# A change to a kernel

A Trainium2 kernel in Tile for eight cores. Each change is traced through the code before it is run; then its result is given, and at the end why.

## The reference

~~~python
import jax, jax.numpy as jnp
from jax import lax
import numpy as np
D_MODEL = 1024
BATCH = 1
SEQ = 512
DEPTH = 1
CHUNK = 64
Q_BLOCK = 2 * CHUNK
MIX_WIDTH = D_MODEL
POOL_WIDTH = MIX_WIDTH // 2
POOL_WINDOWS = (2, 4, 8, 16)
POOL_GROUP = POOL_WIDTH // len(POOL_WINDOWS)
ATTN_WIDTH = MIX_WIDTH - POOL_WIDTH
ATTN_HEADS = 8
HEAD_DIM = ATTN_WIDTH // ATTN_HEADS
IN_WIDTH = POOL_WIDTH + 3 * ATTN_WIDTH + ATTN_HEADS
PEER_HEADS = 8
PEER_KEYS = 128
PEER_EXPERTS = PEER_KEYS * PEER_KEYS
PEER_QUERY = 256
PEER_TOPK = 16
PEER_TOKEN_BLOCK = 128
EPS = 1e-6
kernel_name = "hybrid_pool_fox_peer_block"
def rms_norm(x, g):
    xf = x.astype(jnp.float32)
    y = xf * lax.rsqrt(jnp.mean(xf * xf, axis=-1, keepdims=True) + EPS)
    return (y * g.astype(jnp.float32)).astype(x.dtype)
def pool_mixer(p, w_pool, pool_scale):
    B, S, _ = p.shape
    pf = p.astype(jnp.float32)
    cs = jnp.cumsum(pf, axis=1)
    cs = jnp.concatenate([jnp.zeros_like(cs[:, :1]), cs], axis=1)
    t = jnp.arange(S)
    outs = []
    for gi, w in enumerate(POOL_WINDOWS):
        sl = slice(gi * POOL_GROUP, (gi + 1) * POOL_GROUP)
        start = jnp.maximum(t + 1 - w, 0)
        win_sum = cs[:, 1:, sl] - cs[:, start, sl]
        cnt = (t + 1 - start).astype(jnp.float32)[None, :, None]
        outs.append(win_sum / cnt - pf[:, :, sl])
    pooled = jnp.stack(outs, axis=2).astype(p.dtype)
    y = jnp.einsum('bsgc,gcd->bsgd', pooled, w_pool).reshape(B, S, POOL_WIDTH)
    return y * pool_scale
def forgetting_attention(q, k, v, log_f):
    B, S, H, Dh = q.shape
    F = jnp.cumsum(log_f, axis=1).transpose(0, 2, 1)
    scale = Dh ** -0.5
    outs = []
    for i in range(S // Q_BLOCK):
        q0 = i * Q_BLOCK
        kv_len = q0 + Q_BLOCK
        s = jnp.einsum('bqhd,bkhd->bhqk', q[:, q0:kv_len], k[:, :kv_len]).astype(jnp.float32) * scale
        s = s + F[:, :, q0:kv_len, None] - F[:, :, None, :kv_len]
        qpos = q0 + jnp.arange(Q_BLOCK)
        kpos = jnp.arange(kv_len)
        s = jnp.where(kpos[None, :] <= qpos[:, None], s, -jnp.inf)
        pr = jax.nn.softmax(s, axis=-1)
        outs.append(jnp.einsum('bhqk,bkhd->bqhd', pr.astype(v.dtype), v[:, :kv_len]))
    return jnp.concatenate(outs, axis=1)
def peer_ffn(h, w_query, sub_keys, expert_u, expert_v):
    B, S, D = h.shape
    T = B * S
    ht = h.reshape(T, D)
    q = (ht @ w_query).reshape(T, PEER_HEADS, 2, PEER_QUERY // 2)
    s1 = jnp.einsum('thc,kc->thk', q[:, :, 0], sub_keys[0]).astype(jnp.float32)
    s2 = jnp.einsum('thc,kc->thk', q[:, :, 1], sub_keys[1]).astype(jnp.float32)
    v1, i1 = lax.top_k(s1, PEER_TOPK)
    v2, i2 = lax.top_k(s2, PEER_TOPK)
    cand_s = (v1[..., :, None] + v2[..., None, :]).reshape(T, PEER_HEADS, PEER_TOPK * PEER_TOPK)
    cand_i = (i1[..., :, None] * PEER_KEYS + i2[..., None, :]).reshape(T, PEER_HEADS, PEER_TOPK * PEER_TOPK)
    top_s, top_pos = lax.top_k(cand_s, PEER_TOPK)
    expert_idx = jnp.take_along_axis(cand_i, top_pos, axis=-1)
    gates = jax.nn.softmax(top_s, axis=-1).astype(h.dtype)
    nb = T // PEER_TOKEN_BLOCK
    def block(args):
        xb, idx, g = args
        u = expert_u[idx]
        a = jax.nn.gelu(jnp.einsum('thkd,td->thk', u, xb), approximate=False)
        return jnp.einsum('thk,thkd->td', g * a, expert_v[idx])
    y = lax.map(block, (ht.reshape(nb, PEER_TOKEN_BLOCK, D),
                        expert_idx.reshape(nb, PEER_TOKEN_BLOCK, PEER_HEADS, PEER_TOPK),
                        gates.reshape(nb, PEER_TOKEN_BLOCK, PEER_HEADS, PEER_TOPK)))
    return y.reshape(B, S, D)
def setup_float32(seed: int = 0) -> dict:
    key = jax.random.key(0)
    ks = jax.random.split(key, 16)
    f32 = jnp.float32
    nrm = lambda k, shape, s: jax.random.normal(k, shape, f32) * s
    return {
        "x": jax.random.normal(ks[0], (BATCH, SEQ, D_MODEL), f32),
        "norm1_g": 1.0 + nrm(ks[1], (DEPTH, D_MODEL), 0.02),
        "w_in": nrm(ks[2], (DEPTH, D_MODEL, IN_WIDTH), D_MODEL ** -0.5),
        "b_forget": jax.random.uniform(ks[3], (DEPTH, ATTN_HEADS), f32, 1.0, 4.0),
        "q_norm_g": 1.0 + nrm(ks[4], (DEPTH, ATTN_HEADS, HEAD_DIM), 0.02),
        "k_norm_g": 1.0 + nrm(ks[5], (DEPTH, ATTN_HEADS, HEAD_DIM), 0.02),
        "w_pool": nrm(ks[6], (DEPTH, len(POOL_WINDOWS), POOL_GROUP, POOL_GROUP), POOL_GROUP ** -0.5),
        "pool_scale": 1.0 + nrm(ks[7], (DEPTH, POOL_WIDTH), 0.02),
        "w_out": nrm(ks[8], (DEPTH, MIX_WIDTH, D_MODEL), MIX_WIDTH ** -0.5),
        "norm2_g": 1.0 + nrm(ks[9], (DEPTH, D_MODEL), 0.02),
        "w_query": nrm(ks[10], (DEPTH, D_MODEL, PEER_HEADS * PEER_QUERY), D_MODEL ** -0.5),
        "peer_sub_keys": nrm(ks[11], (DEPTH, 2, PEER_KEYS, PEER_QUERY // 2), (PEER_QUERY // 2) ** -0.5),
        "expert_u": nrm(ks[12], (DEPTH, PEER_EXPERTS, D_MODEL), D_MODEL ** -0.5),
        "expert_v": nrm(ks[13], (DEPTH, PEER_EXPERTS, D_MODEL), PEER_HEADS ** -0.5),
    }
def reference_float32(x, norm1_g, w_in, b_forget, q_norm_g, k_norm_g, w_pool, pool_scale, w_out,
              norm2_g, w_query, peer_sub_keys, expert_u, expert_v):
    B, S, _ = x.shape
    for l in range(DEPTH):
        h = rms_norm(x, norm1_g[l])
        z = h @ w_in[l]
        o = POOL_WIDTH
        z_pool = z[..., :o]
        q = z[..., o:o + ATTN_WIDTH].reshape(B, S, ATTN_HEADS, HEAD_DIM)
        k = z[..., o + ATTN_WIDTH:o + 2 * ATTN_WIDTH].reshape(B, S, ATTN_HEADS, HEAD_DIM)
        v = z[..., o + 2 * ATTN_WIDTH:o + 3 * ATTN_WIDTH].reshape(B, S, ATTN_HEADS, HEAD_DIM)
        f_logit = z[..., o + 3 * ATTN_WIDTH:].astype(jnp.float32) + b_forget[l].astype(jnp.float32)
        log_f = jax.nn.log_sigmoid(f_logit)
        q = rms_norm(q, q_norm_g[l])
        k = rms_norm(k, k_norm_g[l])
        y_pool = pool_mixer(z_pool, w_pool[l], pool_scale[l])
        y_attn = forgetting_attention(q, k, v, log_f).reshape(B, S, ATTN_WIDTH)
        x = x + jnp.concatenate([y_pool, y_attn], axis=-1) @ w_out[l]
        x = x + peer_ffn(rms_norm(x, norm2_g[l]), w_query[l], peer_sub_keys[l], expert_u[l], expert_v[l])
    return x
_drawn_inputs = setup_float32
def setup_float32(seed=0):
    import zlib
    import numpy as np
    out = dict(_drawn_inputs(seed))
    spreads = {}
    factors = {'q_norm_g': 17.762, 'k_norm_g': 17.301, 'pool_scale': 8.341, 'norm2_g': 12.949}
    for name, (base, spread) in spreads.items():
        noise = np.random.default_rng([zlib.crc32(name.encode()), seed]).standard_normal(out[name].shape)
        drawn = base * np.exp(spread * noise) if base else spread * noise
        out[name] = __import__('jax').numpy.asarray(drawn.astype(out[name].dtype))
    for name, factor in factors.items():
        out[name] = (out[name] * factor).astype(out[name].dtype)
    return out
def setup_inputs():
    return {k: jnp.asarray(v).astype(jnp.bfloat16) for k, v in setup_float32(0).items()}
def reference(**inputs):
    out = reference_float32(**{k: v.astype(jnp.float32) for k, v in inputs.items()})
    return jax.tree.map(lambda v: v.astype(jnp.bfloat16), out)
~~~

## The kernel

This version passes the check below. Lines that stand in the diff are not repeated here, as marked.

~~~python
import numpy as np
import concourse.bass as bass
from concourse import mybir
from concourse.kernels.custom_comms.mesh import (
    tile_mesh_allgather_device,
    tile_mesh_alltoall_device,
)
BF = mybir.dt.bfloat16
F32 = mybir.dt.float32
U32 = mybir.dt.uint32
AF = mybir.ActivationFunctionType
OP = mybir.AluOpType
AX = mybir.AxisListType
ALL = ("core_a", "core_b", "hbm")
GROUPS = [list(range(8))]
EPS = 1e-6
NEG = -1e30
def input_shard_spec():
    return {
        "q_norm_g": (None, ALL, None),
        "k_norm_g": (None, ALL, None),
        "b_forget": (None, ALL),
        "w_pool": (None, ("core_a", "core_b"), None, "hbm"),
        "pool_scale": (None, ALL),
        "w_query": (None, None, ALL),
        "expert_u": (None, ALL, None),
        "expert_v": (None, ALL, None),
    }
def _bands():
    out = np.zeros((4, 128, 384), np.float32)
    s = np.arange(128)[:, None]
    t = np.arange(128)[None, :]
    for g, w in enumerate((2, 4, 8, 16)):
        inside = (s <= t) & (s > t - w)
        eye = (s == t).astype(np.float32)
        out[g, :, 0:128] = inside / np.float32(w) - eye
        out[g, :, 128:256] = inside / np.minimum(t + 1, w).astype(np.float32) - eye
        out[g, :, 256:384] = (s > t + 128 - w) / np.float32(w)
    return out
def kernel(tc, ins, outs):
    nc = tc.nc
    x, w_in = ins["x"][0], ins["w_in"][0]
    out = outs[0][0]
    band_dram = nc.inline_tensor(_bands(), name="bands_in")
    pid_s = nc.scalar.partition_id()
    with tc.sbuf_pool(name="keep", bufs=1) as keep:
# ... lines 47 to 53 stand in the diff
        wq = keep.tile([128, 8, 256], BF, name="wq")
        keysT = keep.tile([128, 2, 128], F32, name="keysT")
        h2own = keep.tile([128, 512], BF, name="h2own")
        h2all = keep.tile([128, 8, 512], BF, name="h2all")
        x2r = keep.tile([128, 4, 128], F32, name="x2r")
        io7 = keep.tile([128, 256], U32, name="io7")
        io8 = keep.tile([128, 256], U32, name="io8")
# ... lines 61 to 67 stand in the diff
            wvp = pa.tile([128, 8, 192], BF, name="wvp")
            wf = pa.tile([128, 8, 2], BF, name="wf")
            g1T = pa.tile([128, 8], BF, name="g1T")
            g1f = pa.tile([128, 8], F32, name="g1f")
            gq = pa.tile([64, 1], BF, name="gq")
            gk = pa.tile([64, 1], BF, name="gk")
            gqk = pa.tile([64, 1], F32, name="gqk")
            bfg = pa.tile([128, 1], BF, name="bfg")
            bff = pa.tile([128, 1], F32, name="bff")
            band = pa.tile([128, 384], F32, name="band")
            wp = pa.tile([128, 64], BF, name="wp")
            wpf = pa.tile([128, 64], F32, name="wpf")
            psc = pa.tile([128, 1], BF, name="psc")
# ... lines 81 to 87 stand in the diff
                )
            nc.gpsimd.dma_start(out=g1T[:], in_=ins["norm1_g"][0].rearrange("(k p) -> p k", p=128))
            wv = w_in.rearrange("(k p) c -> p k c", p=128)
            for c0, base in ((0, 512), (64, 1024)):
                nc.scalar.dma_start(
                    out=wi[:, :, c0 : c0 + 64], in_=wv[:, :, bass.ds(pid_s * 64 + base, 64)]
                )
            nc.scalar.dma_start(out=wf[:, :, 0:1], in_=wv[:, :, bass.ds(pid_s + 2048, 1)])
            nc.scalar.dma_start(out=wvp[:, :, 0:64], in_=wv[:, :, bass.ds(pid_s * 64 + 1536, 64)])
            nc.scalar.dma_start(out=wvp[:, :, 64:192], in_=wv[:, :, bass.ds((pid_s // 2) * 128, 128)])
            nc.scalar.dma_start(
                out=band[:], in_=band_dram[bass.ds(pid_s // 2, 1), :, :].rearrange("o p f -> (o p) f")
            )
            nc.gpsimd.memset(identf[:], 0.0)
            nc.gpsimd.affine_select(
                out=identf[:], in_=identf[:], compare_op=OP.not_equal, fill=1.0, base=0,
                pattern=[[-1, 128]], channel_multiplier=1,
            )
            nc.gpsimd.dma_start(out=bfg[:], in_=ins["b_forget"][0:1, :].broadcast_to([128, 1]))
            nc.gpsimd.dma_start(out=gq[:], in_=ins["q_norm_g"][0, 0].unsqueeze(1))
            nc.gpsimd.dma_start(out=gk[:], in_=ins["k_norm_g"][0, 0].unsqueeze(1))
# ... lines 109 to 115 stand in the diff
                out=cmaskb[:], in_=cmaskb[:], compare_op=OP.is_ge, fill=NEG, base=0,
                pattern=[[-1, 128]], channel_multiplier=1,
            )
            nc.gpsimd.dma_start(out=wp[:], in_=ins["w_pool"][0, 0])
# ... lines 120 to 139 stand in the diff
            qklo = pa.tile([128, 8, 128], BF, name="qklo")
            vphi = pa.tile([128, 8, 192], BF, name="vphi")
            fhi = pa.tile([128, 8, 2], BF, name="fhi")
            for k in range(8):
                nc.scalar.activation(qkhi[:, k, :], wi[:, k, :], AF.Copy, scale=g1f[:, k : k + 1])
                nc.vector.scalar_tensor_tensor(
# ... lines 146 to 158 stand in the diff
                    op0=OP.mult, op1=OP.mult, accum_out=ssx[:, j : j + 1],
                )
            nc.vector.tensor_scalar(out=me[:], in0=ssx[:], scalar1=EPS, scalar2=None, op0=OP.add)
            epsme = pa.tile([128, 4], F32, name="epsme")
# ... lines 163 to 172 stand in the diff
            )
# ... lines 174 to 179 stand in the diff
                zqk.append(z)
                for jj in range(2):
                    j = 2 * h + jj
                    for k in range(8):
# ... lines 184 to 206 stand in the diff
                nc.vector.tensor_reduce(
                    out=ssq[:].rearrange("p a s -> p (a s)"), in_=sqz[:], axis=AX.X, op=OP.add
                )
                nc.vector.scalar_tensor_tensor(
                    out=ssq[:], in0=ssq[:], scalar=1.0 / 64,
                    in1=epsme[:, 2 * h : 2 * h + 2].unsqueeze(2).broadcast_to([128, 2, 2]),
                    op0=OP.mult, op1=OP.add,
                )
# ... lines 215 to 288 stand in the diff
                nc.tensor.matmul(
                    s[:, 0:n], qTs[:, 128 * i : 128 * i + 128], kTs[:, 0:n], start=True, stop=False
                )
                nc.tensor.matmul(s[:, n - 128 : n], identb[:], cmaskb[:], start=False, stop=True)
                nm = pa.tile([128, 1], F32, name=f"nm{i}")
                sm = pa.tile([128, 1], F32, name=f"sm{i}")
                pe = pa.tile([128, 512], BF, name=f"pe{i}")
                nc.vector.tensor_reduce(out=nm[:], in_=s[:, 0:n], axis=AX.X, op=OP.max, negate=True)
                nc.scalar.activation(pe[:, 0:n], s[:, 0:n], AF.Exp, bias=nm[:], accum_out=sm[:])
                nc.vector.reciprocal(sm[:], sm[:])
# ... lines 299 to 315 stand in the diff
            for c0 in (256, 0):
                nc.scalar.activation(
                    yf[:, c0 : c0 + 256], y_ps[:, c0 : c0 + 256], AF.Copy, scale=pscf[:]
                )
            nc.scalar.copy(xoT[:], xT[:, :, bass.ds(pid_s * 64, 64)])
            for half in range(2):
                nc.sync.dma_start(
                    out=wo[64 * half : 64 * half + 64, :, :],
                    in_=ins["w_out"][0, 512 * half : 512 * half + 512, :].rearrange(
# ... lines 325 to 344 stand in the diff
                    nc.tensor.matmul(
                        x2p[:, m, :], wo[:, r, 128 * m : 128 * m + 128], Y[:, r, :],
                        start=(r == 0), stop=(r == 7),
                    )
            x2s = pa.tile([128, 64, 8], F32, name="x2s")
            xsq = pa.tile([128, 64, 8], BF, name="xsq")
            r2 = pa.tile([128, 64], F32, name="r2")
            xg = pa.tile([128, 8, 64], F32, name="xg")
            nc.vector.tensor_tensor(
                out=x2s[:].rearrange("p t c -> p c t"), in0=x2p[:], in1=xoT[:], op=OP.add
            )
            nc.scalar.activation(xsq[:], x2s[:], AF.Square)
            nc.vector.tensor_tensor(
# ... lines 358 to 364 stand in the diff
            nc.scalar.activation(r2[:], r2[:], AF.Exp, scale=-0.5)
            nc.vector.tensor_tensor(
                out=h2own[:].rearrange("p (k t) -> p k t", k=8), in0=xg[:],
                in1=r2[:].unsqueeze(1).broadcast_to([128, 8, 64]), op=OP.mult,
            )
# ... lines 370 to 400 stand in the diff
    ) as ps_mm, tc.psum_pool(name="ps_g", bufs=2) as ps_g, tc.psum_pool(
        name="ps_s", bufs=2
    ) as ps_s, tc.psum_pool(name="ps_o", bufs=1) as ps_o:
        qT = pc.tile([128, 2, 512], F32, name="qT")
        for s in range(2):
            qp = ps_mm.tile([128, 512], F32, name="qp", tag="mm")
            for k in range(8):
                nc.tensor.matmul(
                    qp[:].rearrange("p (r t) -> p r t", r=8), wq[:, k, 128 * s : 128 * s + 128],
                    h2all[:, :, 64 * k : 64 * k + 64], start=(k == 0), stop=(k == 7),
                )
            (nc.scalar.copy if s else nc.vector.tensor_copy)(
                qT[:, s, :].rearrange("p (j r i) -> p r j i", r=8, j=4),
                qp[:].rearrange("p (r j i) -> p r j i", r=8, j=4),
            )
        gall = []
        for j in range(4):
            sp = ps_s.tile([128, 512], F32, name="sp", tag="s")
            for s in range(2):
                nc.tensor.matmul(
                    sp[:, 128 * s : 128 * s + 128],
                    qT[:, s, 128 * j : 128 * j + 128],
                    keysT[:, s, :], start=True, stop=True,
                )
            se = pr.tile([128, 256], F32, name="se")
            nc.vector.scalar_tensor_tensor(
                out=se[:].bitcast(U32), in0=sp[:, 0:256].bitcast(U32), scalar=0xFFFFFF80, in1=io7[:],
                op0=OP.bitwise_and, op1=OP.bitwise_or,
            )
            v = pr.tile([128, 2, 16], F32, name="v")
            for s in range(2):
                nc.vector.max(out=v[:, s, 0:8], in_=se[:, 128 * s : 128 * s + 128])
            for s in range(2):
                nc.vector.match_replace(
                    out=se[:, 128 * s : 128 * s + 128], in_to_replace=v[:, s, 0:8],
                    in_values=se[:, 128 * s : 128 * s + 128], imm_value=-3.0e38,
                )
            for s in range(2):
                nc.vector.max(out=v[:, s, 8:16], in_=se[:, 128 * s : 128 * s + 128])
            cd = pr.tile([128, 16, 16], F32, name="cd")
            nc.vector.tensor_tensor(
                out=cd[:], in0=v[:, 0, :].unsqueeze(2).broadcast_to([128, 16, 16]),
                in1=v[:, 1, :].unsqueeze(1).broadcast_to([128, 16, 16]), op=OP.add,
            )
            cf = cd[:].rearrange("p a b -> p (a b)")
            nc.vector.scalar_tensor_tensor(
                out=cf.bitcast(U32), in0=cf.bitcast(U32), scalar=0xFFFFFF00, in1=io8[:],
                op0=OP.bitwise_and, op1=OP.bitwise_or,
            )
            iu = pr.tile([128, 2, 16], U32, name="iu")
            ib = pr.tile([128, 2, 16], BF, name="ib")
            nc.vector.tensor_scalar(
                out=iu[:], in0=v[:].bitcast(U32), scalar1=127, scalar2=None, op0=OP.bitwise_and
            )
            tp = pr.tile([128, 16], F32, name="tp")
            nc.vector.max(out=tp[:, 0:8], in_=cf)
            nc.vector.tensor_copy(ib[:], iu[:])
            nc.vector.match_replace(out=cf, in_to_replace=tp[:, 0:8], in_values=cf, imm_value=-3.0e38)
            nc.vector.max(out=tp[:, 8:16], in_=cf)
            pk = pr.tile([128, 3, 16], BF, name="pk")
            df = pr.tile([128, 16], F32, name="df")
            zz = pr.tile([128, 1], F32, name="zz")
            nc.vector.tensor_scalar(
                out=df[:], in0=tp[:], scalar1=tp[:, 0:1], scalar2=None, op0=OP.subtract
            )
            nc.scalar.activation(df[:], df[:], AF.Exp, accum_out=zz[:])
            pu = pr.tile([128, 2, 16], U32, name="pu")
            pb = pr.tile([128, 2, 16], BF, name="pb")
            nc.vector.tensor_scalar(
                out=pu[:, 0, :], in0=tp[:].bitcast(U32), scalar1=255, scalar2=4,
                op0=OP.bitwise_and, op1=OP.logical_shift_right,
            )
            nc.vector.tensor_scalar(
                out=pu[:, 1, :], in0=tp[:].bitcast(U32), scalar1=15, scalar2=None, op0=OP.bitwise_and
            )
            nc.vector.tensor_copy(pb[:], pu[:])
            nc.vector.reciprocal(zz[:], zz[:])
            oh = pr.tile([128, 2, 16, 16], BF, name="oh")
            for s in range(2):
                nc.vector.tensor_tensor(
                    out=oh[:, s], in0=pb[:, s, :].unsqueeze(1).broadcast_to([128, 16, 16]),
                    in1=ioa[:, s], op=OP.is_equal,
                )
            nc.vector.tensor_scalar(out=pk[:, 2, :], in0=df[:], scalar1=zz[:], scalar2=None, op0=OP.mult)
            for s in range(2):
                nc.vector.tensor_tensor(
                    out=oh[:, s], in0=oh[:, s], in1=ib[:, s, :].unsqueeze(2).broadcast_to([128, 16, 16]),
                    op=OP.mult,
                )
            with nc.allow_low_precision("integers below 128"):
                nc.vector.tensor_reduce(
                    out=pk[:, 0:2, :], in_=oh[:].rearrange("p s a k -> p s k a"), axis=AX.X, op=OP.add
                )
            tpp = ps_s.tile([128, 512], BF, name="tpp", tag="s")
            for m in range(3):
                nc.tensor.transpose(tpp[0:16, 128 * m : 128 * m + 128], pk[:, m, :], identb[:])
            snd = pr.tile([16, 8, 48], BF, name="snd")
            nc.vector.tensor_copy(
# ... lines 499 to 504 stand in the diff
                replica_groups=GROUPS, stream=f"s{j}",
            )
            o1 = pr.tile([128, 128, 16], BF, name="o1")
            o2 = pr.tile([128, 128, 16], BF, name="o2")
            for o, m in ((o1, 0), (o2, 1)):
                nc.vector.tensor_tensor(
                    out=o[:], in0=rcv[:, m, :].unsqueeze(1).broadcast_to([128, 128, 16]), in1=iob[:],
                    op=OP.is_equal,
                )
            nc.vector.tensor_tensor(
                out=o1[:], in0=o1[:], in1=rcv[:, 2, :].unsqueeze(1).broadcast_to([128, 128, 16]), op=OP.mult
            )
            gs = pr.tile([128, 128, 16], BF, name="gs")
            for b in range(4):
                gp = ps_g.tile([128, 4, 128], F32, name="gp", tag="g")
                for t in range(4):
                    nc.tensor.matmul(
                        gp[:, t, :], o2[:, :, 4 * b + t], o1[:, :, 4 * b + t], start=True, stop=True
                    )
                (nc.scalar.copy if b % 2 else nc.vector.tensor_copy)(
                    gs[:, :, 4 * b : 4 * b + 4], gp[:].rearrange("p t e -> p e t")
                )
            ga = pc.tile([128, 8, 256], BF, name=f"ga{j}")
            tile_mesh_alltoall_device(
                tc, ga[:], gs[:].rearrange("p (s l) t -> p s (l t)", s=8), replica_groups=GROUPS,
                stream=f"g{j}",
            )
            gall.append(ga)
        act = pc.tile([128, 16, 512], BF, name="act")
        for l in range(16):
            ap = ps_mm.tile([128, 512], F32, name="ap", tag="mm")
            for k in range(8):
                nc.tensor.matmul(
                    ap[:].rearrange("p (r t) -> p r t", r=8), ut[:, k, 128 * l : 128 * l + 128],
                    h2all[:, :, 64 * k : 64 * k + 64], start=(k == 0), stop=(k == 7),
                )
            nc.scalar.activation(act[:, l, :], ap[:], AF.Gelu)
        for j in range(4):
            pj = pr.tile([128, 16, 128], BF, name="pj")
            nc.vector.tensor_tensor(
                out=pj[:].rearrange("p l (r i) -> p l r i", r=8),
                in0=act[:].rearrange("p l (r j i) -> p l r j i", r=8, j=4)[:, :, :, j, :],
                in1=gall[j][:].rearrange("p r (l i) -> p l r i", l=16),
                op=OP.mult,
            )
            yp = ps_o.tile([128, 2, 512], F32, name="yp", tag="o")
            for dh in range(2):
                for l in range(16):
                    nc.tensor.matmul(
                        yp[:, dh, :], pj[:, l, :], vt[:, l, 512 * dh : 512 * dh + 512],
                        start=(l == 0), stop=(l == 15),
                    )
            ys = pr.tile([128, 1024], BF, name="ys")
            nc.scalar.copy(ys[:, 0:512], yp[:, 0, :])
            nc.vector.tensor_copy(ys[:, 512:1024], yp[:, 1, :])
            yr = pr.tile([128, 8, 128], BF, name="yr")
            tile_mesh_alltoall_device(
                tc, yr[:], ys[:], "R (S i) (c f) -> S (i c) R f", sizes=dict(i=16, c=8),
                replica_groups=GROUPS, stream=f"o{j}",
            )
            yt = pr.tile([128, 128], F32, name="yt")
            fin = pr.tile([128, 128], BF, name="fin")
            fall = pr.tile([128, 8, 128], BF, name="fall")
            nc.vector.tensor_reduce(
                out=yt[:], in_=yr[:].rearrange("p r f -> p f r"), axis=AX.X, op=OP.add
            )
            nc.vector.tensor_tensor(out=fin[:], in0=yt[:], in1=x2r[:, j, :], op=OP.add)
            tile_mesh_allgather_device(
                tc, fall[:], fin[:], "R p f -> S p R f", replica_groups=GROUPS, stream=f"f{j}"
            )
            nc.sync.dma_start(
                out=out.rearrange("t d -> (t d)").rearrange("(r j p f) -> p r j f", r=8, j=4, p=128)[:, :, j, :],
                in_=fall[:],
            )
~~~

## The check

Each version is built for the chip and then run in the instruction-level simulator with its race detector on. The run must end, and the outputs must be finite and agree with the reference within bounds. A version can fail by a data race, a semaphore race, a deadlock, NaN or inf, wrong values, a read of memory that it has not written, or a refusal by the build. The simulator fills memory that was never written with NaN and refuses most reads of bytes that still belong to an earlier tile. Tile gives a tile its slot at its first write; tiles of one tag take their slots in the order in which the code first writes them, while other ready work may be reordered; a deadlock over slots is found when the kernel is built. The race detector takes semaphore waits and drains, with what follows from them, as order. Queue order serves between TensorE's matmuls and transposes, except in the row-tile case below; on another engine it does not order a compute instruction's write after an earlier compute instruction's read, whatever the distance. It also counts as data races, when nothing orders them, two engines on one PSUM bank and 32-partition quadrant, reads included; two matmuls from different row tiles of one tiling mode into one bank and quadrant; and two Pool instructions in which different Q7 cores both read or both write the same 16 partitions, the cores being counted from each operand's start partition. A wait on an engine's compute instruction covers its earlier compute instructions. Most reads of SBUF or PSUM bytes last written under another tensor's name are refused, padding included.

## Change 1, to the kernel above

~~~diff
--- before.py
+++ after.py
@@ -47,7 +47,8 @@
         identf = keep.tile([128, 128], F32, name="identf")
         identb = keep.tile([128, 128], BF, name="identb")
         cmaskb = keep.tile([128, 128], BF, name="cmaskb")
-        trif = keep.tile([128, 512], F32, name="trif")
+        trif = keep.tile([128, 128], F32, name="trif")
+        onesf = keep.tile([128, 128], F32, name="onesf")
         g2T = keep.tile([128, 8], BF, name="g2T")
         ut = keep.tile([128, 8, 2048], BF, name="ut")
         vt = keep.tile([128, 16, 1024], BF, name="vt")
@@ -61,7 +62,11 @@
         ioa = keep.tile([128, 2, 16, 16], BF, name="ioa")
         iob = keep.tile([128, 128, 16], BF, name="iob")
         nc.scalar.preload_act_table_set("natural_log_exp_and_others")
-        with tc.sbuf_pool(name="pa", bufs=1) as pa, tc.psum_pool(name="psA", bufs=4) as psA:
+        with tc.sbuf_pool(name="pa", bufs=1) as pa, tc.psum_pool(
+            name="psA", bufs=3
+        ) as psA, tc.psum_pool(name="psB", bufs=2) as psB, tc.psum_pool(
+            name="psP", bufs=2
+        ) as psP, tc.psum_pool(name="psY", bufs=1) as psY:
             xT = pa.tile([128, 8, 512], BF, name="xT")
             xoT = pa.tile([128, 8, 64], BF, name="xoT")
             wi = pa.tile([128, 8, 128], BF, name="wi")
@@ -81,7 +86,6 @@
             pscf = pa.tile([128, 1], F32, name="pscf")
             wo = pa.tile([128, 8, 1024], BF, name="wo")
             keysb = pa.tile([128, 2, 128], BF, name="keysb")
-            usb = pa.tile([128, 8, 1024], BF, name="usb")
             for j in range(4):
                 nc.sync.dma_start_transpose(
                     out=xT[:, :, 128 * j : 128 * j + 128], in_=x[128 * j : 128 * j + 128, :]
@@ -109,7 +113,7 @@
             nc.gpsimd.memset(trif[:], 1.0)
             nc.gpsimd.affine_select(
                 out=trif[:], in_=trif[:], compare_op=OP.is_ge, fill=0.0, base=0,
-                pattern=[[1, 512]], channel_multiplier=-1,
+                pattern=[[1, 128]], channel_multiplier=-1,
             )
             nc.gpsimd.memset(cmaskb[:], 0.0)
             nc.gpsimd.affine_select(
@@ -120,20 +124,11 @@
             nc.gpsimd.dma_start(out=psc[0:64, :], in_=ins["pool_scale"][0].unsqueeze(1))
             nc.gpsimd.dma_start(out=g2T[:], in_=ins["norm2_g"][0].rearrange("(k p) -> p k", p=128))
             nc.gpsimd.dma_start(out=keysb[:], in_=ins["peer_sub_keys"][0].rearrange("s k c -> k s c"))
-            nc.gpsimd.iota(io7[:], pattern=[[0, 2], [1, 128]], base=0, channel_multiplier=0)
-            nc.gpsimd.iota(io8[:], pattern=[[1, 256]], base=0, channel_multiplier=0)
-            nc.gpsimd.iota(
-                ioa[:], pattern=[[0, 2], [1, 16], [0, 16]], base=0, channel_multiplier=0,
-                allow_small_or_imprecise_dtypes=True,
-            )
-            nc.gpsimd.iota(
-                iob[:], pattern=[[1, 128], [0, 16]], base=0, channel_multiplier=0,
-                allow_small_or_imprecise_dtypes=True,
-            )
             onesq = pa.tile([128, 128], BF, name="onesq")
             epst = pa.tile([128, 1], F32, name="epst")
             nc.vector.memset(onesq[:], 1.0)
             nc.vector.memset(epst[:], EPS)
+            nc.vector.memset(onesf[:], 1.0)
             nc.vector.memset(pscf[64:128, :], 1.0)
             nc.vector.tensor_copy(g1f[:], g1T[:])
             qkhi = pa.tile([128, 8, 128], BF, name="qkhi")
@@ -146,13 +141,14 @@
                     out=qklo[:, k, :], in0=wi[:, k, :], scalar=g1f[:, k : k + 1],
                     in1=qkhi[:, k, :], op0=OP.mult, op1=OP.subtract,
                 )
-            gram = psA.tile([128, 4, 128], F32, name="gram", tag="b")
+            gram = psB.tile([128, 4, 128], F32, name="gram", tag="b")
             ssx = pa.tile([128, 4], F32, name="ssx")
             me = pa.tile([128, 4], F32, name="me")
             for j in range(4):
                 for k in range(8):
                     xs = xT[:, k, 128 * j : 128 * j + 128]
                     nc.tensor.matmul(gram[:, j, :], xs, xs, start=(k == 0), stop=(k == 7))
+            for j in range(4):
                 gj = pa.tile([128, 128], F32, name=f"gj{j}")
                 nc.vector.scalar_tensor_tensor(
                     out=gj[:], in0=gram[:, j, :], scalar=1.0 / 1024, in1=identf[:],
@@ -163,10 +159,20 @@
             nc.vector.tensor_scalar(out=epsme[:], in0=me[:], scalar1=EPS, scalar2=None, op0=OP.mult)
             nc.vector.tensor_tensor(out=fhi[:, :, 0], in0=wf[:, :, 0], in1=g1T[:], op=OP.mult)
             for k in range(8):
-                nc.vector.tensor_scalar(
+                nc.gpsimd.tensor_scalar(
                     out=vphi[:, k, :], in0=wvp[:, k, :], scalar1=g1f[:, k : k + 1],
                     scalar2=None, op0=OP.mult,
                 )
+            nc.gpsimd.iota(io7[:], pattern=[[0, 2], [1, 128]], base=0, channel_multiplier=0)
+            nc.gpsimd.iota(io8[:], pattern=[[1, 256]], base=0, channel_multiplier=0)
+            nc.gpsimd.iota(
+                ioa[:], pattern=[[0, 2], [1, 16], [0, 16]], base=0, channel_multiplier=0,
+                allow_small_or_imprecise_dtypes=True,
+            )
+            nc.gpsimd.iota(
+                iob[:], pattern=[[1, 128], [0, 16]], base=0, channel_multiplier=0,
+                allow_small_or_imprecise_dtypes=True,
+            )
             nc.vector.tensor_copy(identb[:], identf[:])
             nc.vector.scalar_tensor_tensor(
                 out=gqk[:], in0=gq[:], scalar=0.125, in1=gk[:], op0=OP.mult, op1=OP.mult
@@ -174,6 +180,42 @@
             nc.vector.tensor_copy(bff[:], bfg[:])
             nc.vector.tensor_copy(wpf[:], wp[:])
             nc.vector.tensor_copy(pscf[0:64, :], psc[0:64, :])
+            msp = psP.tile([128, 4], F32, name="msp", tag="p")
+            for j in range(4):
+                for k in range(8):
+                    nc.tensor.matmul(
+                        msp[:, j : j + 1], xT[:, k, 128 * j : 128 * j + 128], fhi[:, k, 0:1],
+                        start=(k == 0), stop=(k == 7),
+                    )
+            r1 = pa.tile([128, 4], F32, name="r1")
+            tf = pa.tile([128, 4], F32, name="tf")
+            ab = pa.tile([128, 4], F32, name="ab")
+            nlf = pa.tile([128, 4], F32, name="nlf")
+            nt = pa.tile([128, 4], F32, name="nt")
+            nc.scalar.activation(r1[:], me[:], AF.Ln)
+            nc.scalar.activation(r1[:], r1[:], AF.Exp, scale=-0.5)
+            nc.vector.tensor_tensor(out=tf[:], in0=msp[:], in1=r1[:], op=OP.mult)
+            nc.vector.tensor_scalar(
+                out=tf[:], in0=tf[:], scalar1=bff[:, 0:1], scalar2=None, op0=OP.add
+            )
+            nc.vector.tensor_scalar(
+                out=nt[:], in0=tf[:], scalar1=-1.0, scalar2=0.0, op0=OP.mult, op1=OP.max
+            )
+            nc.vector.scalar_tensor_tensor(
+                out=ab[:], in0=nt[:], scalar=2.0, in1=tf[:], op0=OP.mult, op1=OP.add
+            )
+            nc.scalar.activation(ab[:], ab[:], AF.Exp, scale=-1.0)
+            nc.scalar.activation(ab[:], ab[:], AF.Ln, bias=1.0)
+            nc.vector.tensor_tensor(out=nlf[:], in0=nt[:], in1=ab[:], op=OP.add)
+            pre = pa.tile([128, 4], F32, name="pre")
+            nc.vector.memset(pre[:, 0:1], 0.0)
+            for j in range(3):
+                nc.vector.tensor_tensor(
+                    out=pre[:, j + 1 : j + 2], in0=pre[:, j : j + 1], in1=nlf[:, j : j + 1], op=OP.add
+                )
+            fp = psP.tile([128, 4], F32, name="fp", tag="p")
+            nc.tensor.matmul(fp[:], trif[:], nlf[:], start=True, stop=False)
+            nc.tensor.matmul(fp[:], onesf[:], pre[:], start=False, stop=True)
             zqk = []
             for h in range(2):
                 z = psA.tile([128, 2, 128], F32, name=f"zqk{h}", tag="a")
@@ -184,23 +226,42 @@
                         xs = xT[:, k, 128 * j : 128 * j + 128]
                         nc.tensor.matmul(z[:, jj, :], xs, qkhi[:, k, :], start=(k == 0), stop=False)
                         nc.tensor.matmul(z[:, jj, :], xs, qklo[:, k, :], start=False, stop=(k == 7))
-            msp = psA.tile([128, 4], F32, name="msp", tag="b")
+            vb = pa.tile([128, 4, 64], BF, name="vb")
+            zp = pa.tile([128, 4, 128], F32, name="zp")
             for j in range(4):
+                zvp = psB.tile([128, 192], F32, name="zvp", tag="b")
                 for k in range(8):
                     nc.tensor.matmul(
-                        msp[:, j : j + 1], xT[:, k, 128 * j : 128 * j + 128], fhi[:, k, 0:1],
+                        zvp[:], xT[:, k, 128 * j : 128 * j + 128], vphi[:, k, :],
                         start=(k == 0), stop=(k == 7),
                     )
+                nc.scalar.activation(zp[:, j, :], zvp[:, 64:192], AF.Copy, scale=r1[:, j : j + 1])
+                nc.vector.tensor_scalar(
+                    out=vb[:, j, :], in0=zvp[:, 0:64], scalar1=r1[:, j : j + 1], scalar2=None,
+                    op0=OP.mult,
+                )
+            pool_ps = psB.tile([128, 512], F32, name="pool_ps", tag="b")
+            for j in range(4):
+                o = pool_ps[:, 128 * j : 128 * j + 128]
+                nc.tensor.matmul(
+                    o, zp[:, j, :], band[:, 128:256] if j == 0 else band[:, 0:128],
+                    start=True, stop=(j == 0),
+                )
+                if j:
+                    nc.tensor.matmul(o, zp[:, j - 1, :], band[:, 256:384], start=False, stop=True)
+            pooled = pa.tile([128, 512], F32, name="pooled")
+            nc.scalar.copy(pooled[:], pool_ps[:])
+            y_ps = psY.tile([128, 512], F32, name="y_ps")
+            nc.tensor.matmul(y_ps[0:64, :], wpf[:], pooled[:], start=True, stop=True)
             qTs = pa.tile([65, 512], F32, name="qTs")
             kTs = pa.tile([65, 512], F32, name="kTs")
-            nc.vector.memset(qTs[64:65, :], 1.0)
-            qkTp = psA.tile([128, 512], F32, name="qkTp", tag="a")
+            nc.gpsimd.memset(qTs[64:65, :], 1.0)
             for h in range(2):
                 z = zqk[h]
                 sqz = pa.tile([128, 4, 64], F32, name=f"sqz{h}")
                 ssq = pa.tile([128, 2, 2], F32, name=f"ssq{h}")
                 rqk = pa.tile([128, 2, 2], F32, name=f"rqk{h}")
-                zn = pa.tile([128, 2, 128], F32, name=f"zn{h}")
+                zn = pa.tile([128, 2, 129], F32, name=f"zn{h}")
                 nc.scalar.activation(
                     sqz[:].rearrange("p a c -> p (a c)"), z[:].rearrange("p a c -> p (a c)"), AF.Square
                 )
@@ -215,74 +276,24 @@
                 nc.scalar.activation(rqk[:], ssq[:], AF.Ln)
                 nc.scalar.activation(rqk[:], rqk[:], AF.Exp, scale=-0.5)
                 nc.vector.tensor_tensor(
-                    out=zn[:].rearrange("p a (s c) -> p (a s) c", s=2),
-                    in0=z[:].rearrange("p a (s c) -> p (a s) c", s=2),
-                    in1=rqk[:].rearrange("p a s -> p (a s)").unsqueeze(2).broadcast_to([128, 4, 64]),
+                    out=zn[:, :, 0:128].rearrange("p a (s c) -> p a s c", s=2),
+                    in0=z[:].rearrange("p a (s c) -> p a s c", s=2),
+                    in1=rqk[:].unsqueeze(3).broadcast_to([128, 2, 2, 64]),
                     op=OP.mult,
                 )
+                nc.vector.tensor_copy(zn[:, :, 128], fp[:, 2 * h : 2 * h + 2])
+                qTp = psA.tile([128, 256], F32, name="qTp", tag="a")
+                kTp = psB.tile([128, 256], F32, name="kTp", tag="b")
                 for jj in range(2):
-                    cs = slice(256 * h + 128 * jj, 256 * h + 128 * jj + 128)
-                    nc.tensor.transpose(qkTp[:, cs], zn[:, jj, :], identf[:])
+                    cs = slice(128 * jj, 128 * jj + 128)
+                    nc.tensor.transpose(qTp[0:64, cs], zn[:, jj, 0:64], identf[:])
+                    nc.tensor.transpose(kTp[0:65, cs], zn[:, jj, 64:129], identf[:])
                 cs = slice(256 * h, 256 * h + 256)
+                nc.scalar.copy(kTs[:, cs], kTp[0:65, :])
                 nc.vector.tensor_scalar(
-                    out=qTs[0:64, cs], in0=qkTp[0:64, cs], scalar1=gqk[:, 0:1], scalar2=None, op0=OP.mult
-                )
-                nc.scalar.copy(kTs[0:64, cs], qkTp[64:128, cs])
-            r1 = pa.tile([128, 4], F32, name="r1")
-            tf = pa.tile([128, 4], F32, name="tf")
-            ab = pa.tile([128, 4], F32, name="ab")
-            nlf = pa.tile([128, 4], F32, name="nlf")
-            nt = pa.tile([128, 4], F32, name="nt")
-            nc.scalar.activation(r1[:], me[:], AF.Ln)
-            nc.scalar.activation(r1[:], r1[:], AF.Exp, scale=-0.5)
-            nc.vector.tensor_tensor(out=tf[:], in0=msp[:], in1=r1[:], op=OP.mult)
-            nc.vector.tensor_scalar(
-                out=tf[:], in0=tf[:], scalar1=bff[:, 0:1], scalar2=None, op0=OP.add
-            )
-            nc.vector.tensor_scalar(
-                out=nt[:], in0=tf[:], scalar1=-1.0, scalar2=0.0, op0=OP.mult, op1=OP.max
-            )
-            nc.vector.scalar_tensor_tensor(
-                out=ab[:], in0=nt[:], scalar=2.0, in1=tf[:], op0=OP.mult, op1=OP.add
-            )
-            nc.scalar.activation(ab[:], ab[:], AF.Exp, scale=-1.0)
-            nc.scalar.activation(ab[:], ab[:], AF.Ln, bias=1.0)
-            nc.vector.tensor_tensor(out=nlf[:], in0=nt[:], in1=ab[:], op=OP.add)
-            fp = psA.tile([128, 512], F32, name="fp", tag="b")
-            for j in range(4):
-                nc.tensor.matmul(
-                    fp[64:65, 128 * j : 512], nlf[:, j : j + 1], trif[:, 0 : 512 - 128 * j],
-                    start=(j == 0), stop=(j == 3),
-                )
-            nc.scalar.copy(kTs[64:65, :], fp[64:65, :])
-            vb = pa.tile([128, 4, 64], BF, name="vb")
-            zp = pa.tile([128, 4, 128], F32, name="zp")
-            for h in range(2):
-                zvp = psA.tile([128, 2, 192], F32, name="zvp", tag="b")
-                for jj in range(2):
-                    j = 2 * h + jj
-                    for k in range(8):
-                        nc.tensor.matmul(
-                            zvp[:, jj, :], xT[:, k, 128 * j : 128 * j + 128], vphi[:, k, :],
-                            start=(k == 0), stop=(k == 7),
-                        )
-                    nc.scalar.activation(zp[:, j, :], zvp[:, jj, 64:192], AF.Copy, scale=r1[:, j : j + 1])
-                    nc.vector.tensor_scalar(
-                        out=vb[:, j, :], in0=zvp[:, jj, 0:64], scalar1=r1[:, j : j + 1], scalar2=None,
-                        op0=OP.mult,
-                    )
-            pool_ps = psA.tile([128, 512], F32, name="pool_ps", tag="b")
-            for j in range(4):
-                o = pool_ps[:, 128 * j : 128 * j + 128]
-                nc.tensor.matmul(
-                    o, zp[:, j, :], band[:, 128:256] if j == 0 else band[:, 0:128],
-                    start=True, stop=(j == 0),
-                )
-                if j:
-                    nc.tensor.matmul(o, zp[:, j - 1, :], band[:, 256:384], start=False, stop=True)
-            pooled = pa.tile([128, 512], F32, name="pooled")
-            nc.scalar.copy(pooled[:], pool_ps[:])
-            y_ps = psA.tile([128, 512], F32, name="y_ps", tag="b")
+                    out=qTs[0:64, cs], in0=qTp[0:64, :], scalar1=gqk[:, 0:1], scalar2=None, op0=OP.mult
+                )
+            pes = {}
             for i in (3, 2, 1, 0):
                 n = 128 * i + 128
                 s = psA.tile([128, 512], F32, name="s", tag="a")
@@ -299,17 +310,21 @@
                 nc.vector.tensor_scalar(
                     out=pe[:, 0:n], in0=pe[:, 0:n], scalar1=sm[:], scalar2=None, op0=OP.mult
                 )
-                ptp = psA.tile([128, 4, 128], BF, name="ptp", tag="a")
+                pes[i] = pe
+            for i in (3, 2, 1, 0):
+                pe = pes[i]
+                ptp = psP.tile([128, 4, 128], BF, name="ptp", tag="p")
                 pts = pa.tile([128, 4, 128], BF, name=f"pts{i}")
                 for kk in range(i + 1):
                     nc.tensor.transpose(ptp[:, kk, :], pe[:, 128 * kk : 128 * kk + 128], identb[:])
-                nc.vector.tensor_copy(pts[:, 0 : i + 1, :], ptp[:, 0 : i + 1, :])
+                (nc.scalar.copy if i % 2 else nc.vector.tensor_copy)(
+                    pts[:, 0 : i + 1, :], ptp[:, 0 : i + 1, :]
+                )
                 for kk in range(i + 1):
                     nc.tensor.matmul(
                         y_ps[64:128, 128 * i : 128 * i + 128], vb[:, kk, :], pts[:, kk, :],
                         start=(kk == 0), stop=(kk == i),
                     )
-            nc.tensor.matmul(y_ps[0:64, :], wpf[:], pooled[:], start=True, stop=True)
             yT = pa.tile([128, 8, 64], BF, name="yT")
             Y = pa.tile([128, 8, 64], BF, name="Y")
             yf = yT[:].rearrange("p s t -> p (s t)")
@@ -325,20 +340,28 @@
                         "(r p) d -> p r d", p=64
                     ),
                 )
-            for e in range(4):
+            for e in range(3):
                 nc.sync.dma_start_transpose(
                     out=ut[:, :, 256 * e : 256 * e + 256],
                     in_=ins["expert_u"][0, 256 * e : 256 * e + 256, :],
                 )
             tile_mesh_alltoall_device(tc, Y[:], yT[:], replica_groups=GROUPS, stream="y")
             nc.sync.dma_start(out=wq[:], in_=ins["w_query"][0].rearrange("(k p) c -> p k c", p=128))
-            for e in range(4):
+            usb = vt[:, 6:16, :]
+            def load_u(e):
                 nc.sync.dma_start(
                     out=usb[:, 2 * e : 2 * e + 2, :],
-                    in_=ins["expert_u"][0, 1024 + 256 * e : 1280 + 256 * e, :].rearrange(
+                    in_=ins["expert_u"][0, 768 + 256 * e : 1024 + 256 * e, :].rearrange(
                         "(l p) d -> p l d", p=128
                     ),
                 )
+            def turn_u(pool, tag, e, copy):
+                up = pool.tile([128, 8, 128], BF, name="up", tag=tag)
+                for k in range(8):
+                    nc.tensor.transpose(up[:, k, :], usb[:, e, 128 * k : 128 * k + 128], identb[:])
+                copy(ut[:, :, 768 + 128 * e : 896 + 128 * e], up[:])
+            for e in range(3):
+                load_u(e)
             x2p = psA.tile([128, 8, 64], F32, name="x2p", tag="a")
             for m in range(8):
                 for r in range(8):
@@ -358,7 +381,7 @@
                 out=xg[:], in0=x2s[:].rearrange("p t c -> p c t"),
                 in1=g2T[:].unsqueeze(2).broadcast_to([128, 8, 64]), op=OP.mult,
             )
-            ssp = psA.tile([128, 512], F32, name="ssp", tag="b")
+            ssp = psP.tile([128, 512], F32, name="ssp", tag="p")
             for m in range(8):
                 nc.tensor.matmul(ssp[:, 0:64], onesq[:], xsq[:, :, m], start=(m == 0), stop=(m == 7))
             nc.scalar.activation(r2[:], ssp[:, 0:64], AF.Ln, scale=1.0 / 1024, bias=epst[:])
@@ -370,31 +393,29 @@
             tile_mesh_allgather_device(
                 tc, h2all[:], h2own[:], "R p f -> S p R f", replica_groups=GROUPS, stream="h"
             )
-            kps = psA.tile([128, 512], BF, name="kps", tag="b")
+            kps = psB.tile([128, 512], BF, name="kps", tag="b")
             for s in range(2):
                 nc.tensor.transpose(kps[:, 128 * s : 128 * s + 128], keysb[:, s, :], identb[:])
             nc.vector.tensor_copy(keysT[:].rearrange("p s c -> p (s c)"), kps[:, 0:256])
-            for e in range(8):
-                up = psA.tile([128, 8, 128], BF, name="up", tag="b")
-                for k in range(8):
-                    nc.tensor.transpose(up[:, k, :], usb[:, e, 128 * k : 128 * k + 128], identb[:])
-                (nc.scalar.copy if e % 3 == 2 else nc.vector.tensor_copy)(
-                    ut[:, :, 1024 + 128 * e : 1152 + 128 * e], up[:]
-                )
+            for e in range(6):
+                turn_u(psB, "b", e, nc.scalar.copy if e % 3 == 2 else nc.vector.tensor_copy)
             xrp = psA.tile([128, 4, 128], F32, name="xrp", tag="a")
             for j in range(4):
                 nc.tensor.transpose(
                     xrp[:, j, :], x2s[:, 16 * j : 16 * j + 16, :].rearrange("p i c -> p (i c)"), identf[:]
                 )
             nc.scalar.copy(x2r[:], xrp[:])
-            for l in range(0, 16, 4):
-                nc.vector.tensor_copy(vt[0:1, l, 0:2], h2all[0:1, 0, 0:2])
+            for e in (3, 4):
+                nc.vector.tensor_copy(usb[0:1, 2 * e, 0:2], h2all[0:1, 0, 0:2])
+                load_u(e)
+            for l0, l1 in ((0, 6), (6, 11), (11, 16)):
+                nc.vector.tensor_copy(vt[0:1, l0, 0:2], h2all[0:1, 0, 0:2])
                 nc.sync.dma_start(
-                    out=vt[:, l : l + 4, :],
-                    in_=ins["expert_v"][0, 128 * l : 128 * l + 512, :].rearrange("(l p) d -> p l d", p=128),
-                )
-        _peer(tc, out, keep, h2all, wq, keysT, ut, vt, x2r, identb, io7, io8, ioa, iob)
-def _peer(tc, out, keep, h2all, wq, keysT, ut, vt, x2r, identb, io7, io8, ioa, iob):
+                    out=vt[:, l0:l1, :],
+                    in_=ins["expert_v"][0, 128 * l0 : 128 * l1, :].rearrange("(l p) d -> p l d", p=128),
+                )
+        _peer(tc, out, keep, h2all, wq, keysT, ut, vt, x2r, identb, io7, io8, ioa, iob, turn_u)
+def _peer(tc, out, keep, h2all, wq, keysT, ut, vt, x2r, identb, io7, io8, ioa, iob, turn_u):
     nc = tc.nc
     with tc.sbuf_pool(name="pc", bufs=1) as pc, tc.sbuf_pool(name="pr", bufs=2) as pr, tc.psum_pool(
         name="ps_mm", bufs=2
@@ -499,6 +520,9 @@
                 snd[:].rearrange("p r (m i) -> p m r i", m=3),
                 tpp[0:16, 0:384].rearrange("p (m r i) -> p m r i", m=3, r=8),
             )
+            if j == 0:
+                for e in range(6, 10):
+                    turn_u(ps_g, "g", e, nc.scalar.copy if e % 2 else nc.vector.tensor_copy)
             rcv = pr.tile([128, 3, 16], BF, name="rcv")
             tile_mesh_alltoall_device(
                 tc, rcv[:].rearrange("p m i -> p (m i)"), snd[:], "R k S i -> S (R k) i",
~~~

### Trace

1. The diff in order, contents only.
 - `trif` shrinks to [128,128]; `onesf` is added; the affine pattern becomes `[[1, 128]]`.
 - Pools become psA 3, psB 2, psP 2, psY 1.
 - The tile `usb` in `pa` goes. A view `usb = vt[:, 6:16, :]` comes later.
 - The four iotas move behind the `vphi` scaling, which moves to gpsimd.
 - `gram` takes tag b of psB, and its reads get a separate loop.
 - The `msp`, `r1`, `nlf` chain moves up; `pre` and a [128,4] `fp` replace the row-64 `fp`.
 - `zvp` becomes one tile per j; `pool_ps` and `y_ps[0:64]` move up.
 - `zn` widens to 129; `qkTp` splits into `qTp` and `kTp`.
 - The softmax loop and the `ptp` loop split through `pes`.
 - expert_u: three transposing DMAs instead of four, then `load_u` and `turn_u`, with four `turn_u` calls inside `_peer`.
 - The expert_v load is cut as (0,6), (6,11), (11,16).

2. PSUM space. 3 + 2 + 2 + 1 = 8 banks of 2 KiB, and each tile needs at most one: `gram` 4·128·4 = 2048 B, `zvp` 768 B, `up` 8·128·2 = 2048 B. `_peer` holds 2 + 2 + 2 and one two-bank `yp`, again 8. SBUF loses 16 KiB with the `usb` tile, and the gains are far smaller. Space fits.

3. Slots. Tag a (3): zqk0, zqk1, qTp0, then qTp1 takes the bank of zqk0, whose last reader is the `zn` product of h=0. Tag b (2): gram, four zvp, pool_ps, kTp0, kTp1, kps, ups; each is evacuated without waiting on a later tile of the tag. Tag p (2): msp, fp, ptp3, ptp2, ptp1, ptp0, ssp. ptp3 needs msp's slot, freed by the `tf` product; ptp2 needs fp's slot, freed by the h=1 column copy, which precedes the softmax. Can a cycle form? None of these releases depends on a later tile of its own tag, so no deadlock is seen.

4. The forget sum. `trif[s,t]` is 1 where t - s >= 0, so `trif.T @ nlf` gives the inclusive sum inside block j. `pre` column 0 is memset to 0 and column j+1 adds `nlf` column j, for j = 0, 1, 2, so all four columns are written. `onesf.T @ pre` adds every token of earlier blocks. The first matmul has start=True over all four columns, the second adds on the same columns. The value equals the former row; its sign is still that of `nlf`, which is minus log_f. Correct.

5. `zn` and the transposes. The product fills columns 0 to 127 of both a. `tensor_copy(zn[:, :, 128], fp[:, 2h:2h+2])` fills column 128, with a [128,2] shape on both sides. `zn[:, jj, 64:129]` has 65 columns, hence 65 output partitions, `kTp[0:65]`; row 64 is the forget sum. `kTs[:, cs]` is [65,256], as is `kTp[0:65, :]`. `qTs` row 64 comes from a Pool memset at partition 64; only Pool writes that row, so no two Q7 cores share its bytes. Is the three-free-dimension product legal? The passing `pj` product has the same rank, "p l r i", and one of its inputs here is PSUM, the other SBUF, which keeps the one-PSUM-input limit. Closed.

6. gpsimd `tensor_scalar` of `vphi`: `wvp`, `g1f` and `vphi` are all SBUF, so the Trainium skill's PSUM page, which forbids PSUM to GpSimd, is not touched. All these instructions start at partition 0, so each core keeps its own partitions. The iotas write other tiles, all read only in `_peer`.

7. `y_ps`. The pool matmul writes partitions 0–63, the attention matmuls 64–127, all with K = 128, so there is no pair of different row tiles. `start=True` clears only the quadrants written, so neither half disturbs the other. Readers come later on ScalarE, `yf` reading whole columns after both. Closed.

8. Coverage of `ut`. The transposing DMAs fill columns 0–767 for e = 0, 1, 2. `turn_u` e writes 768 + 128e to 896 + 128e: e = 0 gives 768–895, e = 5 gives 1408–1535, e = 6 gives 1536–1663, e = 9 gives 1920–2047. `load_u` e reads rows 768 + 256e: e = 0 gives 768–1023, e = 4 gives 1792–2047. Block e of `usb` therefore holds rows 768 + 128e onwards. The indices agree, provided the data is still in `usb` when it is turned.

9. Lifetime of `usb`, which is `vt[:, 6:16, :]`, so `usb[:, e, :]` is `vt[:, 6 + e, :]`. In program order:
 - `load_u` 0, 1, 2 write vt 6–11.
 - `turn_u` 0–5 read vt 6–11, before anything else writes them.
 - For e in (3, 4), the marker copy and `load_u(e)` write vt 12–13 and 14–15.
 - The expert_v loop writes `vt[:, 0:6]`, then `vt[:, 6:11]`, then `vt[:, 11:16]`.
 - `_peer` runs `for e in range(6, 10): turn_u(ps_g, "g", e, ...)`, which reads vt 12, 13, 14, 15.
 Question: does the last expert_v DMA overwrite vt 12–15 before those reads? It is the third trip, `l0, l1 = 11, 16`, with `out=vt[:, l0:l1, :]`, and it is traced before `_peer(...)` is called. Vt 12–15 lie in 11–15.

10. Could the order come out the other way? Both accesses go through the same tile `vt`, so the recorded dependencies are `load_u(3)`/`load_u(4)`, then the expert_v write (write after write), then the transposes (read after write). Reordering of ready work cannot move the transposes before a write they depend on. The transposes at j == 0 in `_peer` always see expert_v rows 128·12 to 128·16 - 1, that is 1536–2047. No wait is missing, so this is ordered and not a race; the bytes were written, under the name `vt`, so no read refusal follows either.

11. Effect. `ut[:, :, 1536:2048]` holds expert_v transposed. The `act` loop for l = 12 to 15 uses `ut[:, k, 128l : 128l+128]`, columns 1536–2047, so a quarter of each core's experts get gelu of h·v in place of h·u. expert_u has deviation 1/32 and expert_v 8^-0.5, about 0.35. With norm2_g near 12.9 the activation scale goes from about 13 to about 147. The products stay finite in bf16 and are multiplied by the gates of the chosen experts in those blocks. Each token picks 8·16 = 128 experts, about a quarter of which fall in these blocks, so practically every token is wrong by far more than rounding.

12. Remaining places. The `up` tiles in ps_g are drained by the copies before the `gp` tiles need their banks. `turn_u` closes over `usb`, `identb`, `ut`, all from `keep`, so the pool `pa` ending does not matter. `vt` itself ends with correct expert_v in all 16 blocks. The marker copies touch two bf16 elements that the DMAs behind them rewrite.

13. Weighing. Build, slots and synchronisation show no fault. The one fault is certain on every schedule: the expert_v load of blocks 11–15 precedes `turn_u` 6–9. The expected result is finite but wrong output.

Verdict before the run: it gives wrong values (chance of passing: 3 in 100).

### Result

The version gave wrong values.

~~~text
AssertionError: relative error 4.502589e+00 > 2e-2
assert 4.502588934641585 < 0.02
~~~

## Trying a fix

Steps 9 and 10 found it: the 4.502589 against the 2e-2 bound is the gelu of `ut[:, :, 1536:2048]` holding transposed expert_v, an error of the size step 11 expects. The load of `vt[:, 11:16, :]` must be traced after `turn_u` 6 to 9.

~~~diff
--- before.py
+++ after.py
@@ -409,5 +409,5 @@
                 nc.vector.tensor_copy(usb[0:1, 2 * e, 0:2], h2all[0:1, 0, 0:2])
                 load_u(e)
-            for l0, l1 in ((0, 6), (6, 11), (11, 16)):
+            def load_v(l0, l1):
                 nc.vector.tensor_copy(vt[0:1, l0, 0:2], h2all[0:1, 0, 0:2])
                 nc.sync.dma_start(
@@ -415,6 +415,8 @@
                     in_=ins["expert_v"][0, 128 * l0 : 128 * l1, :].rearrange("(l p) d -> p l d", p=128),
                 )
-        _peer(tc, out, keep, h2all, wq, keysT, ut, vt, x2r, identb, io7, io8, ioa, iob, turn_u)
-def _peer(tc, out, keep, h2all, wq, keysT, ut, vt, x2r, identb, io7, io8, ioa, iob, turn_u):
+            for l0, l1 in ((0, 6), (6, 11)):
+                load_v(l0, l1)
+        _peer(tc, out, keep, h2all, wq, keysT, ut, vt, x2r, identb, io7, io8, ioa, iob, turn_u, load_v)
+def _peer(tc, out, keep, h2all, wq, keysT, ut, vt, x2r, identb, io7, io8, ioa, iob, turn_u, load_v):
     nc = tc.nc
     with tc.sbuf_pool(name="pc", bufs=1) as pc, tc.sbuf_pool(name="pr", bufs=2) as pr, tc.psum_pool(
@@ -524,4 +526,5 @@
                 for e in range(6, 10):
                     turn_u(ps_g, "g", e, nc.scalar.copy if e % 2 else nc.vector.tensor_copy)
+                load_v(11, 16)
             rcv = pr.tile([128, 3, 16], BF, name="rcv")
             tile_mesh_alltoall_device(
~~~

`turn_u` 6 to 9 now read expert_u, and the marker copy and the DMA of blocks 11 to 15 wait for those reads. The `yp` matmuls come later and wait for the DMA. No tile is added; `vt`, `h2all` and `identb` live in `keep`. The loads wait for nothing behind them, so no cycle arises. What remains is a race or second arithmetic fault that the wrong values hid. Chance of passing: 88 in 100.

The patched version passed the check.

The pass confirms the cause: with the load of blocks 11 to 15 behind `turn_u` 6 to 9, the outputs agree; the patched version was not run on a chip. The patch cures the fault and gives up only the early start of that load, block 11 included, which could go early. The forecast's "the marker copy and the DMA of blocks 11 to 15 wait for those reads" holds for the DMA alone: the marker touches block 11, which `turn_u` 5 reads.

## Why change 1 failed

The rule comes from the code: program order over one tile fixes which value a read sees. Tile orders a read after the last write traced before it, and it cannot know that the read was meant for the write before that one. Before the change, `usb` was a tile of its own in `pa`, so no expert_v load could touch the rows waiting to be transposed. A chip running the failing order would compute the same wrong columns; that is not run.

The trace in hindsight. The verdict before the run was right. Steps 9 to 11 decided it, and their block and column ranges recount correctly, as do the eight PSUM banks in step 2 and the index ranges in step 8. The patched version keeps the pools, `fp`, `zn` and the Pool scaling of `vphi`, so its pass supports the conclusions of steps 3 to 7 under the simulator. The reason that step 5 gives for `nc.gpsimd.memset(qTs[64:65, :], 1.0)` is not enough: the check goes by 16 partitions, not by bytes, and counts the cores from each operand's start partition. The memset at partition 64 is therefore core 0's work, while in an iota over 128 partitions core 4 writes partitions 64 to 79. That no race was reported comes from the run, not from that reason. The activation scales in step 11 were an estimate; the message gives only the total error.

To carry over. When a staging buffer becomes a view of a tile that is later filled with its final data, list every load, read and refill of each block in program order, including reads moved into a later function; dependency tracking keeps a wrong order as faithfully as a right one.
